# A change to a kernel

A Trainium2 kernel in raw Bass. Each change is traced through the code before it is run; then its result is given, and at the end why.

## The inputs

From the reference program:

~~~python
D_MODEL = 1024
BATCH = 1
SEQ = 1024
DEPTH = 1
CHUNK = 64
Q_BLOCK = 128
PLE_DIM = 256
D_FF = 4 * D_MODEL
EPS = 1e-6
GLA_HEADS = 4
GLA_DK = D_MODEL // 16
GLA_DV = D_MODEL // 8
GLA_GATE_RANK = 16
GLA_TAU = 16.0
GLA_WIDTH = GLA_HEADS * GLA_DV
MLA_HEADS = 8
MLA_NOPE = 64
MLA_ROPE = 32
MLA_V = 64
MLA_QK = MLA_NOPE + MLA_ROPE
MLA_Q_RANK = 256
MLA_KV_RANK = 128
MLA_WIDTH = MLA_HEADS * MLA_V
ROPE_THETA = 10000.0
D_MIX = GLA_WIDTH + MLA_WIDTH
IN_SPLITS = (GLA_HEADS * GLA_DK, GLA_HEADS * GLA_DK, GLA_WIDTH, GLA_GATE_RANK,
             GLA_WIDTH, MLA_Q_RANK, MLA_KV_RANK, MLA_ROPE)
D_IN = (GLA_HEADS * GLA_DK * 2 + GLA_WIDTH * 2 + GLA_GATE_RANK
        + MLA_Q_RANK + MLA_KV_RANK + MLA_ROPE)
CTX_LEN = 256
GRID_W = 64
N_MIXERS = 3
N_ATTN = (DEPTH + 2) // N_MIXERS
N_FNET = (DEPTH + 1) // N_MIXERS
N_RWKV = DEPTH // N_MIXERS
NORM_EPS = 1e-6
DA_HEADS = 8
DA_HEAD_DIM = D_MODEL // DA_HEADS // 2
ROPE_BASE = 10000.0
SUBLN_EPS = 1e-5
FN_GROUPS = 8
def setup_inputs(seed=0):
    out = dict(first_inputs(seed))
    for name, value in second_inputs(seed + 1).items():
        if name != "x":
            out[name + "_2"] = value
    return out
def setup_inputs(seed=0):
    import zlib
    import numpy as np
    out = dict(_drawn_inputs(seed))
    spreads = {}
    factors = {'gla_gate_b': 3.049,
     'mla_q_norm': 7.237,
     'mla_kv_norm': 3.843,
     'qk_norm_q': 6.832,
     'qk_norm_k': 6.745,
     'ple_norm': 4.795,
     'b_ple_gate': 4.874,
     'ctx_2': 8.0,
     'c_ctx_2': 7.507,
     'norm_gain_2': 8.0,
     'ada_b_2': 8.0,
     'final_gain_2': 7.722,
     'da_lam_q_2': 8.0,
     'da_lam_k_2': 8.0,
     'da_subln_gain_2': 22.15}
    for name, (base, spread) in spreads.items():
        noise = np.random.default_rng([zlib.crc32(name.encode()), seed]).standard_normal(out[name].shape)
        drawn = base * np.exp(spread * noise) if base else spread * noise
        out[name] = jnp.asarray(drawn.astype(out[name].dtype))
    for name, factor in factors.items():
        out[name] = (out[name] * factor).astype(out[name].dtype)
    return out
~~~

## The kernel

This version passes the check below. Parts that the changes do not touch are left out, as marked.

~~~python
from contextlib import ExitStack
import concourse.bass as bass
from concourse import mybir
F32 = mybir.dt.float32
F32R = mybir.dt.float32r
I32 = mybir.dt.int32
ALU = mybir.AluOpType
ACT = mybir.ActivationFunctionType
AX = mybir.AxisListType
P = 128
S = 1024
D = 1024
TT = S // P
KT = D // P
NCOL = 512
# ... lines 16 to 19 left out
GH, GDK, GDV, GR = 4, 64, 128, 16
MH, MNOPE, MROPE, MV, MQK = 8, 64, 32, 64, 96
MQR, MKVR = 256, 128
DH, DD = 8, 64
# ... lines 24 to 29 left out
        self.halves = [None, None]
    def __getitem__(self, at):
        rows, k, cols = at
        half, i = divmod(k, KT // 2)
        return self.halves[half][rows, i, cols]
class Chip:
    def __init__(self, nc, ctx):
        self.nc, self.ctx = nc, ctx
# ... lines 38 to 40 left out
    def sb(self, name, shape, dt=F32, ctx=None):
        return (ctx or self.ctx).enter_context(self.nc.sbuf_tensor(name, shape, dt))
    def hold_x(self, name, ctx, halves=(0, 1)):
# ... lines 44 to 46 left out
    def banks(self, name, ctx, n=8):
        return [ctx.enter_context(self.nc.psum_tensor(f"{name}{i}", [P, NCOL], F32)) for i in range(n)]
    def sem(self, name, ctx):
        s = self.nc.alloc_semaphore(name)
        self.used.append(s)
        return s
# ... lines 53 to 99 left out
    first = [sum(len(part[0]) for part in parts[:h]) for h in range(len(parts) + 1)]
    loads = [t for t, (_, place) in enumerate(tiles) if place is not None]
    N = len(parts) * KT
# ... lines 103 to 109 left out
        banks = c.banks(f"{name}_ps", ctx)
        loaded = {t: c.sem(f"{name}_loaded{t}", ctx) for t in loads}
        ss_ready, mean_ready, rstd_ready, scaled_ready, turned, hi_ready, full_ready, lo_ready = (
            c.sem(f"{name}_{x}", ctx) for x in ("ss_ready", "mean_ready", "rstd_ready", "scaled_ready", "turned",
                                                "hi_ready", "full_ready", "lo_ready"))
# ... lines 115 to 196 left out
    def __init__(self, chip, name, ctx, groups, done=None):
# ... lines 198 to 203 left out
        self.hi_ready = c.sem(f"{name}_w_hi_ready", ctx)
        self.lo_ready = c.sem(f"{name}_w_lo_ready", ctx)
# ... lines 206 to 208 left out
        self.first = [sum(len(x) for x in groups[:g]) for g in range(len(groups) + 1)]
# ... lines 210 to 216 left out
        at = 0
# ... lines 218 to 222 left out
        return sum(len(ap) if isinstance(ap, list) else 1 for m, (_, _, ap) in enumerate(self.chunks[:n + 1])
                   if m % SLOTS == n % SLOTS)
# ... lines 225 to 266 left out
        banks = c.banks(f"{name}_ps", ctx)
# ... lines 268 to 324 left out
def latent_prepare(nc, chip, a, d):
# ... lines 326 to 329 left out
    with ExitStack() as ctx:
        sb = lambda n, s, dt=F32: c.sb("mp_" + n, s, dt, ctx=ctx)
        sem = lambda n: c.sem("mp_" + n, ctx)
# ... lines 333 to 357 left out
        v_hi, v_lo = sb("v_hi", [P, MH, MV], F32R), sb("v_lo", [P, MH, MV], F32R)
        banks = c.banks("mp_ps", ctx)
# ... lines 360 to 369 left out
        roped, turned, hi_ready, lo_ready = sem("roped"), sem("turned"), sem("hi_ready"), sem("lo_ready")
# ... lines 371 to 463 left out
            def high(t):
                for m in range(4):
                    q, g = divmod(m, 2)
                    act.wait_ge(turned, 4 * t + m + 1)
                    if t:
                        act.wait_ge(q_out, 64 * t)
                    nc.scalar.activation(qk_hi[:, q, 4 * g:4 * g + 4, :],
                                         banks[4 * (t % 2) + m][0:MQK].rearrange("p (h n) -> p h n", h=4),
                                         ACT.Copy).then_inc(hi_ready, 1)
# ... lines 473 to 480 left out
        def _(dve):
            steps = [0]
            def step(ins):
                steps[0] += 1
                ins.then_inc(dve_step, 1)
                dve.wait_ge(dve_step, steps[0])
# ... lines 487 to 573 left out
            def low(t):
                for m in range(4):
                    q, g = divmod(m, 2)
                    dve.wait_ge(hi_ready, 4 * t + m + 1)
                    nc.vector.tensor_tensor(qk_lo[:, q, 4 * g:4 * g + 4, :],
                                            banks[4 * (t % 2) + m][0:MQK].rearrange("p (h n) -> p h n", h=4),
                                            qk_hi[:, q, 4 * g:4 * g + 4, :].bitcast(F32), ALU.subtract)\
                        .then_inc(lo_ready, 1)
# ... lines 582 to 590 left out
        def _(pe):
# ... lines 592 to 600 left out
            def up(t):
                tok = slice(t * P, (t + 1) * P)
                bank = banks[4 * (t % 2):4 * (t % 2) + 4]
# ... lines 604 to 615 left out
            def turn(t):
                for q in range(2):
                    pe.wait_ge(roped, 4 * t + 2 * (q + 1))
                    if q:
                        pe.wait_ge(v_lo_ready, t + 1)
                    for g in range(2):
                        for h in range(4):
                            last = nc.tensor.transpose(banks[4 * (t % 2) + 2 * q + g][0:MQK, h * P:(h + 1) * P],
                                                       nrm[:, t % 2, q, 4 * g + h, :], c.ident[:])
                        last.then_inc(turned, 1)
            up(0)
            for t in range(TT):
                if t + 1 < TT:
                    up(t + 1)
                turn(t)
def gated_linear_attention(nc, chip, a, d):
    c = chip
    CH = 4
    UT = CH * P
    UNITS = [(h, p) for h in range(TT // CH) for p in range(GH // 2)]
    LEVELS = (64, 32, 16)
# ... lines 637 to 642 stand in the diff
        qT, kT = sb("qT", [P, 2, S]), sb("kT", [P, 2, S])
# ... lines 644 to 646 left out
        glowT = sb("glowT", [GR, S])
# ... lines 648 to 654 stand in the diff
        expo = sb("expo", [P, 2, UT])
        expn = sb("expn", [P, UT])
        qs = sb("qs", [P, 2, NQ + 1, UT])
# ... lines 658 to 664 stand in the diff
        o_ss, o_ms, o_rs = sb("o_ss", [P, 2]), sb("o_ms", [P, 2]), sb("o_rs", [P, 2, 2])
        on = sb("on", [P, 2, CH, 2 * GDV])
        banks = c.banks("gla_ps", ctx)
# ... lines 668 to 675 left out
        loaded, mask_loaded, v_loaded, gate_loaded = (
            sem(x) for x in ("loaded", "mask_loaded", "v_loaded", "gate_loaded"))
        qk_loaded = [sem(f"qk_loaded{i}") for i in range(2)]
# ... lines 679 to 683 left out
        diff_ready, exp_ready, q_used, k_used = sem("diff_ready"), sem("exp_ready"), sem("q_used"), sem("k_used")
        scored, st_ready, st_used = sem("scored"), sem("st_ready"), sem("st_used")
# ... lines 686 to 689 left out
        turned, hi_ready, lo_ready = sem("turned"), sem("hi_ready"), sem("lo_ready")
        block = ctx.enter_context(nc.Block())
        @block.sync
        def _(sp):
            first, second = slice(0, UT), slice(UT, S)
            for place, src, s in (
                (glow[:], d["zc"][:, :, 0:GR].rearrange("t p n -> p t n"), loaded), (w2[:], a["gla_gate_w2"][0], loaded),
# ... lines 697 to 703 stand in the diff
                (qT[:, :, second], d["gqk"][0:2, :, second].rearrange("k p s -> p k s"), qk_loaded[1]),
                (kT[:, :, second], d["gqk"][2:4, :, second].rearrange("k p s -> p k s"), qk_loaded[1]),
            ):
                sp.dma_start(place, src).then_inc(s, 16)
# ... lines 708 to 712 left out
            for m in range(PIECES):
                g, half = divmod(m, 2)
                cols = slice(g * NCOL, (g + 1) * NCOL)
# ... lines 716 to 729 left out
        def _(pool):
            steps = [0]
            def step(ins):
                steps[0] += 1
                ins.then_inc(pool_step, 1)
                pool.wait_ge(pool_step, steps[0])
# ... lines 736 to 738 left out
            def prep(u, part):
                h, p = UNITS[u]
                kk = kT[:, p, h * UT:(h + 1) * UT]
                pool.wait_ge(qk_loaded[h], 32)
                if u >= 2 and part == 1:
                    pool.wait_ge(st_used, 2 * CH * (u - 1))
                for need, src, dst in ((), ((1, expo[:, 0], 0), (2, expo[:, 1], 1)), ((3, expo[:, 0], 2), (5, expn[:], 3)),
                                       ((7, expo[:, 1], 4),))[part]:
                    pool.wait_ge(exp_ready, 7 * u + need)
                    nc.gpsimd.tensor_tensor(ks[:, u % 2, dst], kk, src, ALU.mult).then_inc(k_used, 1)
# ... lines 749 to 767 left out
        def _(act):
# ... lines 769 to 772 left out
            def step(ins):
                steps[0] += 1
                ins.then_inc(act_step, 1)
                act.wait_ge(act_step, steps[0])
# ... lines 777 to 823 left out
            def out(u):
                h, p = UNITS[u]
                for i in range(2):
                    act.wait_ge(turned, 2 * u + i + 1)
                    nc.scalar.activation(c.Xhi[:, 2 * p + i, h * UT:(h + 1) * UT], banks[0][:], ACT.Copy)\
                        .then_inc(hi_ready, 1)
# ... lines 830 to 845 left out
        def _(dve):
            steps = [0]
            def step(ins):
                steps[0] += 1
                ins.then_inc(dve_step, 1)
                dve.wait_ge(dve_step, steps[0])
# ... lines 852 to 859 left out
            def prep(u, part):
                h, p = UNITS[u]
                qq = qT[:, p, h * UT:(h + 1) * UT]
                par = u % 2
                dve.wait_ge(qk_loaded[h], 32)
                def decayed(i, need, src):
                    dve.wait_ge(exp_ready, 7 * u + need)
                    nc.vector.tensor_tensor(qs[:, par, i], qq, src, ALU.mult).then_inc(q_used, 1)
                if part == 0:
# ... lines 869 to 874 left out
                    if u:
                        dve.wait_ge(exp_ready, 7 * u)
                    nc.vector.tensor_tensor_scan(b[:], reset[:], low[:], 0.0, ALU.mult, ALU.add).then_inc(b_ready, 1)
# ... lines 878 to 882 left out
                if part == 1:
# ... lines 884 to 886 left out
                    step(difference(1, 16, 7))
# ... lines 888 to 892 left out
                if part == 3:
                    decayed(3, 4, expo[:, 1])
                    dve.wait_ge(exp_ready, 7 * u + 6)
                    nc.vector.tensor_copy(dec[:, par], expo[:, 0].rearrange("p (c t) -> p c t", t=P)[:, :, P - 1])\
# ... lines 897 to 899 left out
            def mask(n):
# ... lines 901 to 912 stand in the diff
                dve.wait_ge(update_ready, n + 1)
                dve.wait_ge(st_used, 2 * (n + 1))
                for hd in range(2):
                    rows, cols = slice(64 * hd, 64 * hd + 64), slice(GDV * hd, GDV * (hd + 1))
                    last = nc.vector.scalar_tensor_tensor(
                        out=state[rows, p, cols], in0=state[rows, p, cols], scalar=dec[rows, u % 2, i:i + 1],
                        in1=banks[6][rows, cols], op0=ALU.mult, op1=ALU.add)
# ... lines 920 to 923 left out
                nc.vector.tensor_reduce(out=o_ss[:], in_=o_sq[:].rearrange("p (h n) -> p h n", h=2), op=ALU.add,
                                        axis=AX.X).then_inc(o_summed, 1)
# ... lines 926 to 939 left out
            def out(u):
                h, p = UNITS[u]
                for i in range(2):
                    dve.wait_ge(hi_ready, 2 * u + i + 1)
                    nc.vector.tensor_tensor(c.Xlo[:, 2 * p + i, h * UT:(h + 1) * UT], banks[0][:],
                                            c.Xhi[:, 2 * p + i, h * UT:(h + 1) * UT].bitcast(F32), ALU.subtract)\
                        .then_inc(lo_ready, 1)
# ... lines 947 to 955 left out
            dve.wait_ge(mask_loaded, 16)
# ... lines 957 to 973 left out
        def _(pe):
# ... lines 975 to 988 left out
            def scores(n):
                u, i = divmod(n, CH)
                par = u % 2
                tok = slice(i * P, (i + 1) * P)
# ... lines 993 to 997 left out
                nc.tensor.transpose(banks[5][:, 0:P], ks[:, par, NQ, tok], c.ident[:]).then_inc(kd_turned, 1)
                for hd in range(2):
                    m = 2 * n + hd
# ... lines 1001 to 1010 stand in the diff
                h, p = UNITS[u]
                t, par = h * CH + i, u % 2
                tok = slice(i * P, (i + 1) * P)
# ... lines 1014 to 1022 left out
                nc.tensor.matmul(ob[:, 0:2 * GDV], qs[:, par, NQ, tok], state[:, p], start=True, stop=True,
                                 skip_group_check=True)
                for hd in range(2):
                    m = 2 * n + hd
                    pe.wait_ge(st_ready, m + 1)
                    last = nc.tensor.matmul(ob[:, GDV * hd:GDV * (hd + 1)], st[:, m % 4],
                                            vv[:, GDV * hd:GDV * (hd + 1)], start=False, stop=True,
                                            skip_group_check=True)
                    last.then_inc(st_used, 1)
            def out(u):
                pe.wait_ge(o_done, (u + 1) * CH)
                ahead = min(u + 3, len(UNITS))
                pe.wait_ge(mag_ready, ahead)
                pe.wait_ge(low_ready, ahead)
                for hd in range(2):
                    if 2 * u + hd:
                        pe.wait_ge(lo_ready, 2 * u + hd)
                    for i in range(CH):
                        last = nc.tensor.transpose(banks[0][:, i * P:(i + 1) * P], on[:, u % 2, i, GDV * hd:GDV * (hd + 1)],
                                                   c.ident[:])
                    last.then_inc(turned, 1)
# ... lines 1044 to 1056 left out
            pe.wait_ge(v_loaded, 16)
# ... lines 1058 to 1072 left out
def latent_attention(nc, chip, a, d):
    c = chip
    HEADS_OUT = GH * GDV // P
    QT = S // P
    N = MH * QT
# ... lines 1078 to 1082 left out
    with ExitStack() as ctx:
        sb = lambda n, s, dt=F32: c.sb("ma_" + n, s, dt, ctx=ctx)
        sem = lambda n: c.sem("ma_" + n, ctx)
# ... lines 1086 to 1088 left out
        prob = sb("prob", [P, 3, S])
# ... lines 1090 to 1097 left out
        turn_bank = c.banks("ma_turn", ctx, 3)
        o_bank = c.banks("ma_o", ctx, 1)
        loaded = [sem(f"loaded{i}") for i in range(2)]
        mask_ready, scored, low_score_ready, exp_ready = (
            sem("mask_ready"), sem("scored"), sem("low_score_ready"), sem("exp_ready"))
        inv_ready, diag_ready, turned, hi_ready, lo_ready = (
            sem("inv_ready"), sem("diag_ready"), sem("turned"), sem("hi_ready"), sem("lo_ready"))
# ... lines 1105 to 1107 left out
        o_ready, o_low_ready, o_sum_ready, o_hi, o_lo = (
            sem(x) for x in ("o_ready", "o_low_ready", "o_sum_ready", "o_hi", "o_lo"))
# ... lines 1110 to 1153 left out
            def turn(n, i):
                qt = n % QT
                if i == 0:
                    pe.wait_ge(diag_ready, n + 1)
                m = first_chunk[n] + i
                if m >= 3:
                    pe.wait_ge(lo_ready, m - 2)
                for j in range(4 * i, min(4 * i + 4, qt + 1)):
                    last = nc.tensor.matmul(turn_bank[m % 3][:, (j % 4) * P:(j % 4 + 1) * P],
                                            prob[:, n % 3, j * P:(j + 1) * P], diag[:, n % 3], start=True, stop=True)
                last.then_inc(turned, 1)
# ... lines 1165 to 1194 left out
            def exp(n):
                keys = (n % QT + 1) * P
                act.wait_ge(low_score_ready, n + 1)
                if n >= 3:
                    act.wait_ge(turned, first_chunk[n - 2])
                nc.scalar.activation(prob[:, n % 3, 0:keys], scores[n % 2][:, 0:keys], ACT.Exp, scale=-1.0,
                                     bias=low_score[:, n % 2:n % 2 + 1], accum_out=sums[:, n % 2:n % 2 + 1])\
                    .then_inc(exp_ready, 1)
            def high(n):
                qt = n % QT
                q = slice((qt % 4) * P, (qt % 4 + 1) * P)
                for i in range(qt // 4 + 1):
                    m = first_chunk[n] + i
                    j, e = 4 * i, min(4 * i + 4, qt + 1)
                    act.wait_ge(turned, m + 1)
                    nc.scalar.activation(pT_hi[:, j:e, q],
                                         turn_bank[m % 3][:, 0:(e - j) * P].rearrange("p (j q) -> p j q", q=P),
                                         ACT.Copy).then_inc(hi_ready, 1)
            def out(m):
                h, half = divmod(m, 2)
                act.wait_ge(o_ready, m + 1)
                if m:
                    act.wait_ge(o_sum_ready, m)
                nc.scalar.activation(o_low[:], o_bank[0][MV:2 * MV, :], ACT.Copy).then_inc(o_low_ready, 1)
                act.wait_ge(o_sum_ready, m + 1)
                rows = slice(64 * (h % 2), 64 * (h % 2) + 64)
                nc.scalar.activation(c.Xhi[rows, HEADS_OUT + h // 2, half * NCOL:(half + 1) * NCOL], o_sum[:],
                                     ACT.Copy).then_inc(o_hi, 1)
# ... lines 1223 to 1233 left out
            def row_min(n):
                keys = (n % QT + 1) * P
                i = slice(n % 2, n % 2 + 1)
                dve.wait_ge(scored, n + 1)
                nc.vector.tensor_reduce(out=low_score[:, i], in_=scores[n % 2][:, 0:keys], op=ALU.min, axis=AX.X)\
                    .then_inc(low_score_ready, 1)
# ... lines 1240 to 1245 left out
            def low(n):
                qt = n % QT
                q = slice((qt % 4) * P, (qt % 4 + 1) * P)
                for i in range(qt // 4 + 1):
                    m = first_chunk[n] + i
                    j, e = 4 * i, min(4 * i + 4, qt + 1)
                    dve.wait_ge(hi_ready, m + 1)
                    nc.vector.tensor_tensor(pT_lo[:, j:e, q],
                                            turn_bank[m % 3][:, 0:(e - j) * P].rearrange("p (j q) -> p j q", q=P),
                                            pT_hi[:, j:e, q].bitcast(F32), ALU.subtract).then_inc(lo_ready, 1)
            def out(m):
                h, half = divmod(m, 2)
                dve.wait_ge(o_low_ready, m + 1)
                if m:
                    dve.wait_ge(o_lo, m)
                nc.vector.tensor_tensor(o_sum[:], o_bank[0][0:MV, :], o_low[:], ALU.add).then_inc(o_sum_ready, 1)
                dve.wait_ge(o_hi, m + 1)
                rows = slice(64 * (h % 2), 64 * (h % 2) + 64)
                cols = slice(half * NCOL, (half + 1) * NCOL)
                nc.vector.tensor_tensor(c.Xlo[rows, HEADS_OUT + h // 2, cols], o_sum[:],
                                        c.Xhi[rows, HEADS_OUT + h // 2, cols].bitcast(F32), ALU.subtract)\
                    .then_inc(o_lo, 1)
# ... lines 1268 to 1298 left out
        banks = c.banks(f"{name}_ps", ctx)
# ... lines 1300 to 1347 left out
        sb = lambda n, s, dt=F32: c.sb("mlp_" + n, s, dt, ctx=ctx)
        sem = lambda n: c.sem("mlp_" + n, ctx)
# ... lines 1350 to 1472 left out
    for half in range(HALVES):
# ... lines 1474 to 1477 left out
        sb = lambda n, s, dt=F32: c.sb("ple_" + n, s, dt, ctx=ctx)
        sem = lambda n: c.sem("ple_" + n, ctx)
# ... lines 1480 to 1485 left out
        banks = c.banks("ple_ps", ctx)
        loaded, bias_loaded = [sem(f"loaded{i}") for i in range(2)], sem("bias_loaded")
        turned, hi_ready, lo_ready = sem("turned"), sem("hi_ready"), sem("lo_ready")
# ... lines 1489 to 1571 left out
def differential_project(nc, chip, a, d, ctx_hi, ctx_lo):
# ... lines 1573 to 1582 left out
    BANKS = 4
    Q_SCALE = -DD ** -0.5
    with ExitStack() as ctx:
        sb = lambda n, s, dt=F32: c.sb("dp_" + n, s, dt, ctx=ctx)
        sem = lambda n: c.sem("dp_" + n, ctx)
# ... lines 1588 to 1593 left out
        banks = c.banks("dp_ps", ctx, BANKS)
        turn = [ctx.enter_context(nc.psum_tensor(f"dp_turn{i}", [P, 2 * NCOL], F32)) for i in range(2)]
        loaded = sem("loaded")
        dve_step, doubled, roped, turned, hi_ready, lo_ready, stored = (
            sem("dve_step"), sem("doubled"), sem("roped"), sem("turned"), sem("hi_ready"), sem("lo_ready"), sem("stored"))
        block = ctx.enter_context(nc.Block())
        N = len(outs)
# ... lines 1601 to 1656 left out
        def _(act):
            def store(n):
                g, o = outs[n]
                act.wait_ge(lo_ready, n + 1)
                for place, which in places(n):
                    t = (out_hi, out_lo)[which]
                    if g in Q_G + K_G:
                        src = t[0:rows_of(g)].bitcast(F32).rearrange("p (h z s) -> p h z s", h=4, z=2)
# ... lines 1665 to 1695 left out
        def _(dve):
            dve.wait_ge(loaded, 32)
            steps = [0]
            def step(ins):
                steps[0] += 1
                ins.then_inc(dve_step, 1)
                dve.wait_ge(dve_step, steps[0])
            def low(n):
                g, o = outs[n]
                dve.wait_ge(hi_ready, n + 1)
                if g in Q_G:
                    nc.vector.scalar_tensor_tensor(out=out_hi[64:P, :], in0=turn[n % 2][64:P, :], scalar=Q_SCALE,
                                                   in1=out_hi[64:P, :].bitcast(F32), op0=ALU.mult,
                                                   op1=ALU.subtract).then_inc(lo_ready, 1)
# ... lines 1710 to 1712 left out
                elif g in V_G:
                    nc.vector.tensor_tensor(out_lo[:, 0:NCOL], banks[n % BANKS][:], out_hi[:, 0:NCOL].bitcast(F32),
                                            ALU.subtract).then_inc(lo_ready, 1)
                else:
                    nc.vector.memset(tmp[0:1, 0, 0:1], 0.0).then_inc(lo_ready, 1)
            for n, (g, o) in enumerate(outs):
                if n < R:
# ... lines 1720 to 1723 left out
                    if o < TT:
# ... lines 1725 to 1730 left out
                        for i, (f0, f1, op) in enumerate(((cs, sn, ALU.subtract), (sn, cs, ALU.add))):
# ... lines 1732 to 1734 left out
                            step(nc.vector.tensor_tensor(v, x[:, :, :, 1], f1, ALU.mult))
# ... lines 1736 to 1743 left out
                    if n:
                        low(n - 1)
                    if n == R - 1:
                        low(n)
                else:
                    low(n)
def differential_attention(nc, chip, a, d):
    c = chip
    K = S + CTX
    KB = K // P
# ... lines 1754 to 1765 stand in the diff
        q = sb("q", [P, 2, 2, S], F32R)
# ... lines 1767 to 1780 stand in the diff
        lam_loaded, lam_step, lam_summed, lam_exped = (
            sem("lam_loaded"), sem("lam_step"), sem("lam_summed"), sem("lam_exped"))
        scored, low_score_ready, exp_ready = sem("scored"), sem("low_score_ready"), sem("exp_ready")
        inv_ready, ratio_ready, rest_scaled, prob_ready = (
# ... lines 1785 to 1793 stand in the diff
                s = h % 2
                hi, lo = d["dk_hi"][h, z], d["dk_lo"][h, z]
# ... lines 1796 to 1830 stand in the diff
                    if h == 0:
                        pe.wait_ge(z_loaded[z], 16 * 5)
# ... lines 1833 to 1839 stand in the diff
                                                k[:, s, z, at:end], start=(i == 0), stop=(i == 1))
                last.then_inc(scored, 1)
# ... lines 1842 to 1949 stand in the diff
            nc.vector.tensor_tensor(lam_prod[:], lam_in[:, 0], lam_in[:, 1], ALU.mult).then_inc(lam_step, 1)
            dve.wait_ge(lam_step, 1)
            nc.vector.tensor_reduce(out=lam_sum[:], in_=lam_prod[:], op=ALU.add, axis=AX.X).then_inc(lam_summed, 1)
            dve.wait_ge(lam_exped, 1)
            nc.vector.tensor_tensor(lam[:], lam_exp[:, 1:2], lam_exp[:, 0:1], ALU.subtract).then_inc(lam_step, 1)
# ... lines 1955 to 1969 stand in the diff
                dve.wait_ge(inv_ready, n + 1)
# ... lines 1971 to 1995 stand in the diff
    QT2 = TT // HALVES
# ... lines 1997 to 2001 left out
    BANKS = 5
    ZS = 4
    with ExitStack() as ctx:
        sb = lambda n, s, dt=F32: c.sb("hp_" + n, s, dt, ctx=ctx)
        sem = lambda n: c.sem("hp_" + n, ctx)
# ... lines 2007 to 2012 left out
        rows = sb("rows", [DH, DH, P])
# ... lines 2014 to 2016 left out
        banks = c.banks("hp_ps", ctx, BANKS)
# ... lines 2018 to 2022 left out
        squared, summed, logged, rstd_ready, wide_ready, scaled, y_ready, hi_ready, lo_ready = (
# ... lines 2024 to 2029 left out
        def _(sp):
            def load_o(half, h):
                if half:
                    sp.wait_ge(lo_ready, h + 1)
                sp.dma_start(o[:, h], d["do"][h, :, half * NCOL:(half + 1) * NCOL]).then_inc(o_loaded[h], 16)
# ... lines 2035 to 2074 left out
        def _(act):
# ... lines 2076 to 2081 left out
            def high(n):
                half, h = divmod(n, DH)
                act.wait_ge(y_ready, n + 1)
                nc.scalar.activation(c.Xhi[:, h, half * NCOL:(half + 1) * NCOL], o[:, h], ACT.Copy)\
                    .then_inc(hi_ready, 1)
# ... lines 2087 to 2181 left out
            def low(n):
                half, h = divmod(n, DH)
                cols = slice(half * NCOL, (half + 1) * NCOL)
                dve.wait_ge(hi_ready, n + 1)
                nc.vector.tensor_tensor(c.Xlo[:, h, cols], o[:, h], c.Xhi[:, h, cols].bitcast(F32), ALU.subtract)\
                    .then_inc(lo_ready, 1)
# ... lines 2188 to 2216 left out
        sb = lambda n, s, dt=F32: c.sb("fn_" + n, s, dt, ctx=ctx)
        sem = lambda n: c.sem("fn_" + n, ctx)
# ... lines 2219 to 2243 left out
def program(nc, a, out):
    with ExitStack() as ctx:
        ctx.enter_context(nc.allow_non_contiguous_dma(reason="gains and transposed results"))
# ... lines 2247 to 2261 left out
        with ExitStack() as x_ctx:
# ... lines 2263 to 2265 left out
            rows = [slice(k * P, (k + 1) * P) for k in range(KT)]
# ... lines 2267 to 2314 left out
def shape_constants():
    import numpy as np
    f = np.float32
    inv = (f(10000.0) ** (-np.arange(0, MROPE, 2, dtype=f) / f(MROPE))).astype(f)
    n = np.arange(S)
# ... lines 2320 to 2329 stand in the diff
    from concourse.bass_utils import run_bass_kernel_spmd
    nc = bacc.Bacc("TRN2", target_bir_lowering=False, num_devices=1)
    arrays, args = {}, {}
    for name, array in [(n, inputs[n]) for n in _INS] + list(shape_constants().items()):
        array = np.ascontiguousarray(array)
# ... lines 2335 to 2341 left out
~~~

## The check

Each version is built for the chip and then run in the instruction-level simulator with its race detector on. The run must end, and the outputs must be finite and agree with the reference within bounds. A version can fail by a data race, a semaphore race, a deadlock, NaN or inf, wrong values, a read of memory that it has not written, or a refusal by the build. The simulator fills memory that was never written with NaN and refuses most reads of bytes that still belong to an earlier tile.

## Change 1, to the kernel above

~~~diff
--- before.py
+++ after.py
@@ -637,6 +637,8 @@
     TAU = 16.0
     NQ = len(LEVELS) + 1
     CHUNKS = len(UNITS) * CH
+    BLOCKS = ([(0, 0, P, 0, P)] + [(1, at, 64, 0, 64) for at in range(0, P, 64)] +
+              [(NQ - 1, at, 32, 0, 32) for at in range(0, P, 32)] + [(2, at, 16, 16, 16) for at in range(0, P, 32)])
     with ExitStack() as ctx:
         sb = lambda n, s, dt=F32: c.sb("gla_" + n, s, dt, ctx=ctx)
         sem = lambda n: c.sem("gla_" + n, ctx)
@@ -648,7 +650,7 @@
         w2 = sb("w2", [GR, 2 * P])
         gb = sb("gb", [P, 2])
         gain = sb("gain", [P, GDV])
-        masks = sb("masks", [P, NQ, P])
+        causal = sb("causal", [P, P])
         reset = sb("reset", [P, UT])
         low, mag, b = sb("low", [P, UT]), sb("mag", [P, UT]), sb("b", [P, UT])
         diff = sb("diff", [P, 2, UT])
@@ -658,7 +660,6 @@
         ks = sb("ks", [P, 2, NQ + 1, UT])
         dec = sb("dec", [P, 2, CH])
         state = sb("state", [P, 2, 2 * GDV])
-        masked = sb("masked", [P, 2, NQ, P])
         st = sb("st", [P, 4, P])
         kdt = sb("kdt", [P, 2, P])
         o_sq = sb("o_sq", [P, 2 * GDV])
@@ -697,7 +698,7 @@
                 (gb[:], a["gla_gate_b"][0].rearrange("(k p) -> p k", p=P), loaded),
                 (qT[:, :, first], d["gqk"][0:2, :, first].rearrange("k p s -> p k s"), qk_loaded[0]),
                 (kT[:, :, first], d["gqk"][2:4, :, first].rearrange("k p s -> p k s"), qk_loaded[0]),
-                (masks[:], a["gla_masks"], mask_loaded),
+                (causal[:], a["gla_causal"], mask_loaded),
                 (v, d["gv"].rearrange("t p n -> p t n"), v_loaded),
                 (gain[:], a["gla_out_norm"].to_broadcast([P, GDV]), gate_loaded),
                 (gate, d["gr"].rearrange("t p n -> p t n"), gate_loaded),
@@ -901,12 +902,10 @@
                 for hd in range(2):
                     m = 2 * n + hd
                     dve.wait_ge(scored, m + 1)
-                    step(nc.vector.tensor_tensor(masked[:, m % 2].rearrange("p a b -> p (a b)"), banks[1 + m % 2][:],
-                                                 masks[:].rearrange("p a b -> p (a b)"), ALU.mult))
                     if m >= 4:
                         dve.wait_ge(st_used, m - 3)
-                    nc.vector.tensor_reduce(out=st[:, m % 4], in_=masked[:, m % 2].rearrange("p a b -> p b a"),
-                                            op=ALU.add, axis=AX.X).then_inc(st_ready, 1)
+                    nc.vector.tensor_tensor(st[:, m % 4], banks[1 + m % 2][:, 0:P], causal[:], ALU.mult)\
+                        .then_inc(st_ready, 1)
             def advance(n):
                 u, i = divmod(n, CH)
                 h, p = UNITS[u]
@@ -1001,10 +1000,11 @@
                     rows = slice(64 * hd, 64 * hd + 64)
                     if m >= 2:
                         pe.wait_ge(st_ready, m - 1)
-                    for lv in range(NQ):
-                        last = nc.tensor.matmul(banks[1 + m % 2][:, lv * P:(lv + 1) * P], ks[rows, par, lv, tok],
-                                                qs[rows, par, lv, tok], start=(lv == 0), stop=True,
-                                                skip_group_check=True)
+                    for lv, at, n_s, ahead, n_t in BLOCKS:
+                        at_s, at_t = i * P + at, i * P + at + ahead
+                        last = nc.tensor.matmul(banks[1 + m % 2][at:at + n_s, at + ahead:at + ahead + n_t],
+                                                ks[rows, par, lv, at_s:at_s + n_s], qs[rows, par, lv, at_t:at_t + n_t],
+                                                start=True, stop=True, skip_group_check=True)
                     last.then_inc(scored, 1)
             def outputs(n):
                 u, i = divmod(n, CH)
@@ -1754,12 +1754,9 @@
     QT = S // P
     N = DH * QT
     CHUNKS = -(-KB // 4)
-    AHEAD = 5
     BUF = 4
     PIECES = [(at, min(at + NCOL, K)) for at in range(0, K, NCOL)]
-    def halves(n):
-        first = AHEAD + 8 * (n // 4) + (n % 4) + (4 if n % 4 else 0)
-        return range(min(first, 2 * N), min(first + (1 if n % 4 else 5), 2 * N))
+    STEPS = range(-3, N + 1)
     with ExitStack() as ctx:
         sb = lambda n, s, dt=F32: c.sb("da_" + n, s, dt, ctx=ctx)
         sem = lambda n: c.sem("da_" + n, ctx)
@@ -1767,14 +1764,14 @@
         k_hi, k_lo = sb("k_hi", [P, 2, 2, K], F32R), sb("k_lo", [P, 2, 2, K], F32R)
         v_hi, v_lo = sb("v_hi", [P, 2, KB, P], F32R), sb("v_lo", [P, 2, KB, P], F32R)
         prob = sb("prob", [P, BUF, 2, K])
-        aT_hi, aT_lo = sb("aT_hi", [P, KB, NCOL], F32R), sb("aT_lo", [P, KB, NCOL], F32R)
+        aT_hi, aT_lo = sb("aT_hi", [P, 2, KB, P], F32R), sb("aT_lo", [P, 2, KB, P], F32R)
         low_score, inv, ratio = sb("low_score", [P, N, 2]), sb("inv", [P, N]), sb("ratio", [P, N])
         sums = c.da_sums
         lam_in, lam_prod = sb("lam_in", [P, 2, 2, DD]), sb("lam_prod", [P, 2, DD])
         lam_sum, lam_exp, lam = sb("lam_sum", [P, 2]), sb("lam_exp", [P, 2]), sb("lam", [P, 1])
         o_sb = sb("o_sb", [P, 2, NCOL])
         scores = [ctx.enter_context(nc.psum_tensor(f"da_scores{i}", [P, 3 * NCOL], F32)) for i in range(2)]
-        turn_bank = c.banks("da_turn", ctx, 2)
+        bank_a, bank_b = c.banks("da_turn", ctx, 2)
         z_loaded = [sem(f"z_loaded{i}") for i in range(2)]
         qk_loaded = [sem(f"qk_loaded{i}") for i in range(2)]
         v_loaded = [sem(f"v_loaded{i}") for i in range(2)]
@@ -1785,9 +1782,9 @@
             sem(x) for x in ("inv_ready", "ratio_ready", "rest_scaled", "prob_ready"))
         turned, hi_ready, lo_ready = sem("turned"), sem("hi_ready"), sem("lo_ready")
         o_ready, o_copied = sem("o_ready"), sem("o_copied")
-        chunk_used = sem("chunk_used")
         o_stored = [sem(f"o_stored{i}") for i in range(2)]
         block = ctx.enter_context(nc.Block())
+        turn_bank = lambda i: bank_a if i == 0 else bank_b
         @block.sync
         def _(sp):
             def load_qk(h, z, signal):
@@ -1796,35 +1793,32 @@
                 for place, src in ((q[:, s, z], d["dq"][h, z]), (k_hi[0:DD, s, z], hi), (k_hi[DD:P, s, z], hi),
                                    (k_lo[0:DD, s, z], lo), (k_lo[DD:P, s, z], lo)):
                     sp.dma_start(place.bitcast(F32), src).then_inc(signal, 16)
+            def load_v(h):
+                s = h % 2
+                for place, src in ((v_hi[:, s], d["dv_hi"][h]), (v_lo[:, s], d["dv_lo"][h])):
+                    sp.dma_start(place.bitcast(F32), src).then_inc(v_loaded[s], 16)
             load_qk(0, 0, z_loaded[0])
             load_qk(0, 1, z_loaded[1])
             sp.dma_start(lam_in[:, 0], a["da_lam_q_2"].to_broadcast([P, 2, DD])).then_inc(lam_loaded, 16)
             sp.dma_start(lam_in[:, 1], a["da_lam_k_2"].to_broadcast([P, 2, DD])).then_inc(lam_loaded, 16)
-            for h in range(DH):
-                s = h % 2
-                if h >= 2:
-                    sp.wait_ge(scored, 2 * QT * (h - 1))
-                if h:
-                    load_qk(h, 0, qk_loaded[s])
-                    load_qk(h, 1, qk_loaded[s])
-                if h >= 2:
-                    sp.wait_ge(o_ready, 2 * (h - 1))
-                for place, src in ((v_hi[:, s], d["dv_hi"][h]), (v_lo[:, s], d["dv_lo"][h])):
-                    sp.dma_start(place.bitcast(F32), src).then_inc(v_loaded[s], 16)
-        def chunk_bank(m):
-            g, k = divmod(m, 4 * CHUNKS)
-            return turn_bank[(g + max(k, 2)) % 2]
-        def wait_bank_read(pe, m):
-            g, k = divmod(m, 4 * CHUNKS)
-            if k == 3:
-                if g:
-                    pe.wait_ge(o_copied, g)
-            elif m:
-                pe.wait_ge(lo_ready, m if k < 3 else m - 1)
+            load_v(0)
+            load_qk(1, 0, qk_loaded[1])
+            load_qk(1, 1, qk_loaded[1])
+            load_v(1)
+            for m in range(N // 4):
+                h, half = divmod(m, 2)
+                sp.wait_ge(o_copied, 4 * (m + 1))
+                sp.dma_start(d["do"][h, :, half * NCOL:(half + 1) * NCOL], o_sb[:, m % 2]).then_inc(o_stored[m % 2], 16)
+                if half and h + 2 < DH:
+                    sp.wait_ge(scored, 2 * QT * (h + 1))
+                    load_qk(h + 2, 0, qk_loaded[h % 2])
+                    load_qk(h + 2, 1, qk_loaded[h % 2])
+                    load_v(h + 2)
+            for i in range(2):
+                sp.wait_ge(o_stored[i], 16 * (N // 8))
         @block.tensor
         def _(pe):
-            def score(x):
-                n, z = divmod(x, 2)
+            def score(n, z):
                 h, qt = divmod(n, QT)
                 s = h % 2
                 if qt == 0:
@@ -1833,7 +1827,7 @@
                     elif z == 0:
                         pe.wait_ge(qk_loaded[s], 16 * 10 * ((h + 1) // 2 if s else h // 2))
                 if n:
-                    pe.wait_ge(exp_ready, x - 1)
+                    pe.wait_ge(exp_ready, 2 * n + z - 1)
                 for at, end in PIECES:
                     for i, k in enumerate((k_hi, k_lo)):
                         last = nc.tensor.matmul(scores[z][:, at:end], q[:, s, z, qt * P:(qt + 1) * P],
@@ -1842,108 +1836,89 @@
             def turn(n, i):
                 if i == 0:
                     pe.wait_ge(prob_ready, n + 1)
-                bank = chunk_bank(CHUNKS * n + i)
-                wait_bank_read(pe, CHUNKS * n + i)
+                    if n >= 2:
+                        pe.wait_ge(o_copied, n - 1)
+                elif CHUNKS * n + i >= CHUNKS:
+                    pe.wait_ge(lo_ready, CHUNKS * n if i == 1 else CHUNKS * n + 2)
+                elif i == 2:
+                    pe.wait_ge(lo_ready, 2)
                 for j in range(4 * i, min(4 * i + 4, KB)):
-                    last = nc.tensor.transpose(bank[:, (j % 4) * P:(j % 4 + 1) * P],
+                    last = nc.tensor.transpose(turn_bank(i)[:, (j % 4) * P:(j % 4 + 1) * P],
                                                prob[:, n % BUF, 0, j * P:(j + 1) * P], c.ident[:])
                 last.then_inc(turned, 1)
-            def values(m, j):
-                v = m // 2 % 2
-                n = 4 * m + 3
-                if j == 0:
-                    if m % 2 == 0:
-                        pe.wait_ge(v_loaded[v], 32 * (m // 4 + 1))
-                    pe.wait_ge(lo_ready, CHUNKS * n + 2)
-                elif j % 4 == 0:
-                    pe.wait_ge(lo_ready, CHUNKS * n + j // 4 + 1)
-                for x, y in ((v_hi, aT_hi), (v_hi, aT_lo), (v_lo, aT_hi)):
-                    last = nc.tensor.matmul(turn_bank[m % 2][:], x[:, v, j], y[:, j],
-                                            start=(j == 0 and x is v_hi and y is aT_hi),
-                                            stop=(j == KB - 1 and x is v_lo))
-                if j == KB - 1:
+            def values(n, blocks):
+                h, qt = divmod(n, QT)
+                s = h % 2
+                if blocks[0] == 0:
+                    if qt == 0:
+                        pe.wait_ge(v_loaded[s], 32 * (h // 2 + 1))
+                    pe.wait_ge(lo_ready, min(CHUNKS * (n + 1) + 1, CHUNKS * N))
+                for j in blocks:
+                    for x, y in ((v_hi, aT_hi), (v_hi, aT_lo), (v_lo, aT_hi)):
+                        last = nc.tensor.matmul(bank_a[:, 0:P], x[:, s, j], y[:, n % 2, j],
+                                                start=(j == 0 and x is v_hi and y is aT_hi),
+                                                stop=(j == KB - 1 and x is v_lo))
+                if blocks[-1] == KB - 1:
                     last.then_inc(o_ready, 1)
-                elif j % 4 == 3:
-                    last.then_inc(chunk_used, 1)
-            for x in range(AHEAD):
-                score(x)
-            for n in range(N + 1):
-                begun = list(halves(n)) if n < N else []
-                heavy = n % 4 == 0 and n > 0
-                m = n // 4 - 1
-                for i in range(CHUNKS):
-                    if heavy:
-                        for j in range(4 * i, min(4 * i + 4, KB)):
-                            if j % 4 == 2 and begun:
-                                score(begun.pop(0))
-                            values(m, j)
-                    elif n == 0 and begun:
-                        score(begun.pop(0))
-                    if n < N:
-                        turn(n, i)
-                    if begun and (heavy or n == 0 or i == 0):
-                        score(begun.pop(0))
-                for x in begun:
-                    score(x)
+            for n in STEPS:
+                if 0 <= n < N:
+                    turn(n, 0)
+                    turn(n, 1)
+                if n + 3 < N:
+                    score(n + 3, 0)
+                if n >= 1:
+                    values(n - 1, range(0, KB // 2))
+                if 0 <= n < N:
+                    turn(n, 2)
+                if n >= 1:
+                    values(n - 1, range(KB // 2, KB))
+                if n + 3 < N:
+                    score(n + 3, 1)
         @block.scalar
         def _(act):
             act.wait_ge(lam_summed, 1)
             nc.scalar.activation(lam_exp[:], lam_sum[:], ACT.Exp).then_inc(lam_exped, 1)
-            def exp(x):
-                n, z = divmod(x, 2)
-                act.wait_ge(low_score_ready, x + 1)
+            def exp(n, z):
+                act.wait_ge(low_score_ready, 2 * n + z + 1)
                 if n >= BUF:
                     act.wait_ge(turned, CHUNKS * (n - BUF + 1))
                 nc.scalar.activation(prob[:, n % BUF, z], scores[z][:, 0:K], ACT.Exp, scale=-1.0,
                                      bias=low_score[:, n, z:z + 1], accum_out=sums[:, n, z:z + 1])\
                     .then_inc(exp_ready, 1)
             def high(n, i):
-                qs = slice((n % 4) * P, (n % 4 + 1) * P)
                 j, e = 4 * i, min(4 * i + 4, KB)
                 act.wait_ge(turned, CHUNKS * n + i + 1)
-                if n % 4 == 0 and n and i < 2:
-                    act.wait_ge(chunk_used, 2 * (n // 4 - 1) + i + 1)
-                nc.scalar.activation(aT_hi[:, j:e, qs],
-                                     chunk_bank(CHUNKS * n + i)[:, 0:(e - j) * P]
-                                     .rearrange("p (j q) -> p j q", q=P), ACT.Copy).then_inc(hi_ready, 1)
-            def out(m):
-                act.wait_ge(o_ready, m + 1)
-                if m >= 2:
+                if i == 0 and n >= 2:
+                    act.wait_ge(o_ready, n - 1)
+                nc.scalar.activation(aT_hi[:, n % 2, j:e],
+                                     turn_bank(i)[:, 0:(e - j) * P].rearrange("p (j q) -> p j q", q=P),
+                                     ACT.Copy).then_inc(hi_ready, 1)
+            def out(n):
+                m, i = divmod(n, 4)
+                act.wait_ge(o_ready, n + 1)
+                if m >= 2 and i == 0:
                     act.wait_ge(o_stored[m % 2], 16 * (m // 2))
-                nc.scalar.activation(o_sb[:, m % 2], turn_bank[m % 2][:], ACT.Copy)\
-                    .then_inc(o_copied, 1)
-            for x in range(AHEAD):
-                exp(x)
-            for n in range(N):
-                begun = list(halves(n))
-                for i in range(CHUNKS):
-                    if begun and (n % 4 == 0 or i == 1):
-                        exp(begun.pop(0))
-                    if n % 4 == 0 and n and i == 2:
-                        out(n // 4 - 1)
-                    high(n, i)
-                    if begun and n % 4 == 0:
-                        exp(begun.pop(0))
-                for x in begun:
-                    exp(x)
-            out(N // 4 - 1)
+                nc.scalar.activation(o_sb[:, m % 2, i * P:(i + 1) * P], bank_a[:, 0:P], ACT.Copy).then_inc(o_copied, 1)
+            for n in STEPS:
+                if 0 <= n < N:
+                    high(n, 0)
+                    high(n, 1)
+                if 0 <= n + 2 < N:
+                    exp(n + 2, 1)
+                if 0 <= n < N:
+                    high(n, 2)
+                if n >= 1:
+                    out(n - 1)
+                if n + 3 < N:
+                    exp(n + 3, 0)
         @block.gpsimd
         def _(pool):
-            for n in range(N + 1):
-                if n < N:
-                    pool.wait_ge(ratio_ready, n + 1)
-                    p0, p1 = prob[:, n % BUF, 0], prob[:, n % BUF, 1]
-                    nc.gpsimd.tensor_scalar(p1, p1, ratio[:, n:n + 1], 1.0, ALU.mult, ALU.mult).then_inc(rest_scaled, 1)
-                    pool.wait_ge(rest_scaled, n + 1)
-                    nc.gpsimd.tensor_tensor(p0, p0, p1, ALU.add).then_inc(prob_ready, 1)
-                if n % 4 == 3 and n > 4 or n == N:
-                    m = n // 4 - 1
-                    h, half = divmod(m, 2)
-                    pool.wait_ge(o_copied, m + 1)
-                    pool.dma_start(d["do"][h, :, half * NCOL:(half + 1) * NCOL], o_sb[:, m % 2])\
-                        .then_inc(o_stored[m % 2], 16)
-            for i in range(2):
-                pool.wait_ge(o_stored[i], 16 * (N // 8))
+            for n in range(N):
+                pool.wait_ge(ratio_ready, n + 1)
+                p0, p1 = prob[:, n % BUF, 0], prob[:, n % BUF, 1]
+                nc.gpsimd.tensor_scalar(p1, p1, ratio[:, n:n + 1], 1.0, ALU.mult, ALU.mult).then_inc(rest_scaled, 1)
+                pool.wait_ge(rest_scaled, n + 1)
+                nc.gpsimd.tensor_tensor(p0, p0, p1, ALU.add).then_inc(prob_ready, 1)
         @block.vector
         def _(dve):
             dve.wait_ge(lam_loaded, 32)
@@ -1955,15 +1930,10 @@
             dve.wait_ge(lam_step, 2)
             nc.vector.tensor_scalar(lam[:], lam[:], -LAMBDA_INIT, None, ALU.add).then_inc(lam_step, 1)
             dve.wait_ge(lam_step, 3)
-            def row_min(x):
-                n, z = divmod(x, 2)
-                dve.wait_ge(scored, x + 1)
+            def row_min(n, z):
+                dve.wait_ge(scored, 2 * n + z + 1)
                 nc.vector.tensor_reduce(out=low_score[:, n, z:z + 1], in_=scores[z][:, 0:K], op=ALU.min,
                                         axis=AX.X).then_inc(low_score_ready, 1)
-                if z == 0 and n:
-                    weigh(n - 1)
-                elif x == 2 * N - 1:
-                    weigh(N - 1)
             def weigh(n):
                 dve.wait_ge(exp_ready, 2 * n + 2)
                 nc.vector.reciprocal(inv[:, n:n + 1], sums[:, n, 1:2]).then_inc(inv_ready, 1)
@@ -1971,25 +1941,23 @@
                 nc.vector.tensor_scalar(ratio[:, n:n + 1], inv[:, n:n + 1], sums[:, n, 0:1], lam[:], ALU.mult, ALU.mult)\
                     .then_inc(ratio_ready, 1)
             def low(n, i):
-                qs = slice((n % 4) * P, (n % 4 + 1) * P)
                 j, e = 4 * i, min(4 * i + 4, KB)
                 dve.wait_ge(hi_ready, CHUNKS * n + i + 1)
-                nc.vector.tensor_tensor(aT_lo[:, j:e, qs],
-                                        chunk_bank(CHUNKS * n + i)[:, 0:(e - j) * P]
-                                        .rearrange("p (j q) -> p j q", q=P),
-                                        aT_hi[:, j:e, qs].bitcast(F32), ALU.subtract).then_inc(lo_ready, 1)
-            for x in range(AHEAD):
-                row_min(x)
-            for n in range(N):
-                begun = list(halves(n))
-                for i in range(CHUNKS):
-                    if begun and (n % 4 == 0 or i == 1):
-                        row_min(begun.pop(0))
-                    low(n, i)
-                    if begun and n % 4 == 0:
-                        row_min(begun.pop(0))
-                for x in begun:
-                    row_min(x)
+                nc.vector.tensor_tensor(aT_lo[:, n % 2, j:e],
+                                        turn_bank(i)[:, 0:(e - j) * P].rearrange("p (j q) -> p j q", q=P),
+                                        aT_hi[:, n % 2, j:e].bitcast(F32), ALU.subtract).then_inc(lo_ready, 1)
+            for n in STEPS:
+                if 0 <= n + 2 < N:
+                    row_min(n + 2, 1)
+                if 0 <= n < N:
+                    low(n, 0)
+                    low(n, 1)
+                if n + 3 < N:
+                    row_min(n + 3, 0)
+                if 0 <= n < N:
+                    low(n, 2)
+                if 0 <= n + 2 < N:
+                    weigh(n + 2)
 def head_norm_project(nc, chip, a, d):
     c = chip
     SUB_EPS = 1e-5
@@ -2320,10 +2288,8 @@
     axis = (f(10000.0) ** (-np.arange(0, 32, 2, dtype=f) / f(32))).astype(f)
     ang = np.concatenate([(n // 64).astype(f)[:, None] * axis, (n % 64).astype(f)[:, None] * axis], axis=1)
     s, t = np.arange(P)[:, None], np.arange(P)[None, :]
-    masks = [(s // (2 * h) == t // (2 * h)) & (s % (2 * h) < h) & (t % (2 * h) >= h) for h in (64, 32, 16)]
-    masks.append((s // 16 == t // 16) & (s <= t))
     return {"inv_freq": inv[None], "da_cos": np.cos(ang).astype(f), "da_sin": np.sin(ang).astype(f),
-            "gla_masks": np.stack(masks, axis=1).astype(f)}
+            "gla_causal": (s <= t).astype(f)}
 def kernel(**inputs):
     import numpy as np
     import concourse.bacc as bacc
~~~

### Trace

1. Hunks in order.
 - GLA: `BLOCKS` added: nine tiles of (level, start, rows, column offset, columns).
 - `masks` [P,4,P] becomes `causal` [P,P]; `masked` goes; the load uses `a["gla_causal"]`.
 - `mask(n)`: one product from `banks[1 + m % 2][:, 0:P]` to `st`.
 - `scores(n)`: nine matmuls into one [P,P] square, each `start=True`.
 - Differential attention: `AHEAD`, `halves`, `chunk_used` go; `STEPS` is -3..64; `aT_hi/lo` become [P,2,KB,P]; `bank_a` serves chunk 0 and values, `bank_b` chunks 1 and 2; stores move from pool to SP; PE, ACT and DVE orders are rewritten.
 - Constants: `gla_masks` becomes `gla_causal`.

2. Do the GLA tiles cover the right pairs? `LEVELS` is 64, 32, 16, so levels 0, 1, 2 and local level 3. The old masks used level 0 for s<64<=t; level 1 inside a 64 block, first half to second; level 2 likewise inside 32; level 3 inside 16 with s<=t. The new order writes 128x128 with level 0, then 64x64 at 0 and 64 with level 1, then 32x32 at 0, 32, 64, 96 with level 3, then rows at..at+15, columns at+16..at+31 with level 2. For s=5, t=20 the last writer is level 2; s=5, t=40 is level 1; s=5, t=100 is level 0; s=20, t=25 is level 3. Each equals the old selection. The pairs with s>t keep stale levels, and `causal` (`s <= t`) zeroes them. Old code multiplied every level over the whole square by 0 or 1, so an infinity there would already have given NaN; these unused entries come from the same products.

3. Do the repeated `start=True` flags spoil anything? Each clears bits over the bank and the quadrants it writes, and the Trainium skill's PSUM page states that only bits are cleared, not data. No tile accumulates, so overwrite is all that is needed. Columns 0..127 are fully written by the first tile before DVE reads them.

4. Legality: output start partitions are 0, 32, 64, 96, row counts 128, 64, 32, 16, none crossing its column tile; contraction is 64 rows from 0 or 64. The TensorE page lists 0/32/64/96 as positions. Row tile goes with hd, and the bank is 1 + m%2 = 1 + hd, so different row tiles never share a score bank. `last.then_inc(scored, 1)` sits on the ninth matmul; the TensorE page says matmuls complete in program order, so it covers all nine.

5. GLA waits: the removed `step` only ordered `masked` with the reduction, and both are gone. `steps[0]` counts dynamically, so no value shifts. PE still waits `st_ready >= m-1` before reusing a bank: m=2 waits 1, the product of m=0. `st` reuse keeps `st_used >= m-3`. The product takes one PSUM and one SBUF input. `causal` is loaded with `mask_loaded`, awaited by `dve.wait_ge(mask_loaded, 16)`; the constants loop supplies its name.

6. Attention numbers: N=64, K=1280, KB=10, CHUNKS=3. PE step n: turns (n,0),(n,1), score(n+3,0), values(n-1,0..4), turn(n,2), values(n-1,5..9), score(n+3,1). Scores therefore run x=0,1,2... `exp` at step n does (n+2,1), then (n+3,0); `row_min` the same. All cumulative counts match: score (n,z) waits `2n+z-1`, which is exp(n-1,z).

7. First trips. Step -3: score(0,0), score(0,1); DVE row_min(0,0); ACT exp(0,0). Step -2: PE score(1,0) needs exp count 1; score(1,1) needs 2, which ACT gives from exp(0,1) after row_min(0,1). DVE weigh(0) needs count 2, met. Step 0: turn(0,0) needs `prob_ready` 1, fed by weigh(0). No circle.

8. `bank_a` across the first two trips: does turn(1,0) overwrite what low(0,0) still reads? For n=1 its branch waits only `prob_ready`, with no o_copied. But PE issued turn(0,2) earlier, whose `elif i == 2: pe.wait_ge(lo_ready, 2)` requires low(0,0) and low(0,1). The gap is closed there.

9. `bank_a` in the middle, n=20: turn(20,0) waits o_copied 19, which is out(18), the last user. values(19) waits lo_ready 61: three for each of 20 tiles plus low(20,0), so bank_a is read and all of aT slot 19%2 is ready. out(19) waits o_ready 20. turn(21,0) waits o_copied 20, which is out(19). The accumulation of values is split around turn(20,2), but that writes bank_b; `start` is set once at j=0.

10. `bank_b`: turn(n,1) waits lo_ready 3n (low(n-1,2)); turn(n,2) waits 3n+2 (low(n,1)). ACT and DVE on one bank are ordered by hi_ready, then lo_ready through PE. Scores banks: row_min precedes exp by low_score_ready, exp precedes the next score.

11. aT slots: high(n,0) waits o_ready n-1, that is values(n-2), same parity. High(n,1) and high(n,2) follow on ACT, and DVE writes aT_lo after hi_ready, so it inherits the order. `prob`: exp(n) for n>=4 waits turned 3(n-3), all turns of n-4, which themselves follow the pool's last write of that buffer.

12. Deadlock in a middle trip: PE score(n+3,0) needs exp(n+2,0) from ACT step n-1; that follows out(n-2), needing values finished in PE step n-1. Values(n-1) needs low(n,0), placed before row_min(n+3,0) on DVE. turn(n,2) needs low(n,1), also before it. row_min(n+3,0) needs a score already issued. score(n+3,1) needs exp(n+2,1), which ACT does before high(n,2), and its row_min is first in DVE step n, fed by PE step n-1. weigh(n+2) needs the same exp. Every wait points backward.

13. Last trip: n=61 ends weigh(63) and exp(63,1). Step 64 has values(63) with `min(193, 192)`=192, attainable, and out(63) makes 64 copies.

14. SP: store m waits 4(m+1) copies; m=15 waits 64. out(8), opening m=2, waits o_stored[0] 16; SP reaches store 0 after only its initial loads. For h=0 the reload follows m=1: 8 copies mean all values of head 0 are done, `scored` 16 all its scores. So q, k and v slots are free. score(16,0) waits qk_loaded[0] 160; head 1 waits 160 on the other, and v waits 32 or 64. Each slot's semaphore rises again only after its earlier wait passed. Final `16 * (N // 8)`=128 matches eight stores per parity.

15. Space: aT falls from 20480 to 10240 bytes per partition per tensor, GLA drops masks, and six score banks plus two remain eight. The matmul operands stay F32R; values now takes 128 moving columns, within 512.

16. No fault emerged. The riskiest access is the reuse of `bank_a` by turn(1,0), closed by `pe.wait_ge(lo_ready, 2)`; next is the 32-aligned small tiles, supported by the listed tile positions. The expectation is a pass, with residual doubt over builder checks on small tiles.

Verdict before the run: it passes the check (chance of passing: 85 in 100).

### Result

The version failed with a data race.

~~~text
PsumBankConflict: PSUM bank conflict (core 0): Activation READ(da_turn0) and the earlier PE WRITE(da_turn0) both use PSUM bank 6, partitions 0-31, and nothing orders them: the earlier instruction is PE instruction #11960 and engine Activation is only synchronized with PE instructions through #11958.
Prior Instruction I-21408 :  PE Matmult out=[dt.float32@da_turn0_set:[[512, 128], [1, 128]]] in=[dt.float32r@da_aT_lo_set+1280:[[2560, 128], [1, 128]], dt.float32r@da_v_hi_set+1280:[[2560, 128], [1, 128]]] start_tensor_calc=False stop_tensor_calc=False tile_size=(128, 128) tile_position=(0, 0) 
Current Instruction I-22402 : ACT Activation wait:S[da_o_ready]>=63 out=[dt.float32@da_o_sb_set+768:[[1024, 128], [1, 128]]] in=[dt.float32@da_turn0_set:[[512, 128], [1, 128]], 0, 1, 0] func=ActivationFunctionType.Copy  update:S[da_o_copied]++1
~~~

## Trying a fix

ACT's out(62), waiting `da_o_ready` >= 63 and writing `o_sb` at 768 (m%2=1, i=2), reads `bank_a` while PE #11960, the second matmul of values(63) at j=0 (`aT_lo` slot 1), writes it. `o_ready` 63 covers PE only through #11958, the end of values(62). Earlier, values(n) follows turn(n+1,0), whose `pe.wait_ge(o_copied, n - 1)`, taken at n+1, waits for `o_copied` n, hence out(n-1). Step 64 has no turn(64,0): the last such wait, in turn(63,0), asks only 62, and values(63) asks only `lo_ready` 192, through the `min` clamp the change added. DVE's lows do not follow out(62). PE must await `o_copied` 63 before the first matmul of values(63). Placing it in `values` covers the last tile alone; the other printed bank reuses keep their waits.

~~~diff
--- before.py
+++ after.py
@@ -1854,4 +1854,6 @@
                         pe.wait_ge(v_loaded[s], 32 * (h // 2 + 1))
                     pe.wait_ge(lo_ready, min(CHUNKS * (n + 1) + 1, CHUNKS * N))
+                    if n == N - 1:
+                        pe.wait_ge(o_copied, n)
                 for j in blocks:
                     for x, y in ((v_hi, aT_hi), (v_hi, aT_lo), (v_lo, aT_hi)):
~~~

The new wait holds values(63) until out(62) has made copy 63. That copy needs only `o_ready` 63 from values(62), issued earlier on PE, and the highs of tile 63, so no circle arises. Copy 64 comes from out(63), which follows values(63) and therefore the wait, so the count cannot race. No space is added. What remains is a wrong value or another conflict hidden by this late stop; the recounted waits make that unlikely. Chance of passing: 90 in 100.

The patched version passed the check.

The patched version passes the whole check, so the PSUM conflict is gone and it hid no other fault that the check reports; the patched version was not run on a chip. The patch cures the fault. It gives up only the overlap of `values(63)` with `out(62)`, which was the race itself. The same wait, written there as `pe.wait_ge(o_copied, n - 1)`, could stand in the `STEPS` loop before `values(n - 1, range(0, KB // 2))`.

## Why change 1 failed

Two engines that use one PSUM bank and quadrant need an order between them. The Trainium skill's PSUM page makes this harmful on a chip: a TensorE write against a ScalarE read raises `PSUM_COLLISION` and can spoil the read, and a late copy would see overwritten data. Before the change, `wait_bank_read` took `o_copied` at `k == 3` inside each group of four tiles after the first, so the last group had the wait too.

The trace in hindsight. Step 13 went wrong. It says "Step 64 has values(63) with `min(193, 192)`=192, attainable, and out(63) makes 64 copies." It checked that the wait can be met, not what it orders. Step 9 had found the `o_copied` wait in `turn(n, 0)` that releases `bank_a`, but in a middle trip only. The guard `if 0 <= n < N:` removes it from step 64, and the ACT order, `high(n, 2)` then `out(n - 1)`, keeps a wait on `lo_ready` from standing in for it.

Steps 1 and 4 also miscount: `BLOCKS` has 1 + 2 + 4 + 4 = 11 tiles, not nine, so the increment is on the eleventh matmul. That miscount does not affect the result. Step 16 concludes "No fault emerged" and ranks the reuse of `bank_a` by turn(1,0) as the riskiest access; that reuse is ordered, and the one by values(63) was not.

To carry over. When a software-pipelined loop guards a PSUM bank with a wait inside one stage, run the epilogue where that stage is skipped, and check that the stages still writing the bank are ordered after its last reader, by their own wait or by another one.
